# A change to a kernel

A Trainium2 kernel in Tile. Each change is traced through the code before it is run; then its result is given, and at the end why.

## The inputs

From the reference program:

~~~python
D_MODEL = 1024
BATCH = 1
SEQ = 1024
DEPTH = 1
CHUNK = 64
MEM_LEN = 256
CONV_DIM = D_MODEL
CONV_WIDTH = 3
SB_HEADS = 16
SB_HEAD_DIM = 64
SB_DIM = SB_HEADS * SB_HEAD_DIM
SB_BLOCK = 128
X_HEADS = 4
X_HEAD_DIM = 256
X_DIM = X_HEADS * X_HEAD_DIM
N_BRANCH = 3
D_FF = 4 * D_MODEL
EPS = 1e-6
IN_SPLITS = [CONV_DIM, CONV_DIM, CONV_DIM, SB_DIM, SB_DIM, SB_DIM, X_DIM, N_BRANCH * D_MODEL]
IN_COLS = int(sum(IN_SPLITS))
kernel_name = "hybrid_conv_stickbreaking_memxattn_block"
_drawn_inputs = setup_inputs
def setup_inputs(seed: int = 0) -> dict:
    key = jax.random.key(seed)
    ks = jax.random.split(key, 20)
    f32 = jnp.float32
    def nrm(k, shape, fan_in):
        return jax.random.normal(k, shape, f32) * (fan_in ** -0.5)
    def gain(k, shape):
        return 1.0 + 0.02 * jax.random.normal(k, shape, f32)
    L = DEPTH
    return {
        "x": jax.random.normal(ks[0], (BATCH, SEQ, D_MODEL), f32),
        "mem": jax.random.normal(ks[1], (BATCH, MEM_LEN, D_MODEL), f32),
        "g_mix": gain(ks[2], (L, D_MODEL)),
        "g_mem": gain(ks[3], (L, D_MODEL)),
        "w_in": nrm(ks[4], (L, D_MODEL, IN_COLS), D_MODEL),
        "conv_w": nrm(ks[5], (L, CONV_WIDTH, CONV_DIM), CONV_WIDTH),
        "w_conv_out": nrm(ks[6], (L, CONV_DIM, D_MODEL), CONV_DIM),
        "w_sb_out": nrm(ks[7], (L, SB_DIM, D_MODEL), SB_DIM),
        "q_norm_g": gain(ks[8], (L, X_HEAD_DIM)),
        "k_norm_g": gain(ks[9], (L, X_HEAD_DIM)),
        "w_mem_kv": nrm(ks[10], (L, D_MODEL, 2 * X_DIM), D_MODEL),
        "w_x_out": nrm(ks[11], (L, X_DIM, D_MODEL), X_DIM),
        "w_out": nrm(ks[12], (L, D_MODEL, D_MODEL), D_MODEL),
        "g_mlp": gain(ks[13], (L, D_MODEL)),
        "w_up": nrm(ks[14], (L, D_MODEL, D_FF), D_MODEL),
        "w_down": nrm(ks[15], (L, D_FF, D_MODEL), D_FF),
    }
def setup_inputs(seed=0):
    import zlib
    import numpy as np
    out = dict(_drawn_inputs(seed))
    spreads = {}
    factors = {'g_mix': 2.896, 'g_mem': 8.0, 'q_norm_g': 8.0, 'k_norm_g': 8.0, 'g_mlp': 12.154}
    for name, (base, spread) in spreads.items():
        noise = np.random.default_rng([zlib.crc32(name.encode()), seed]).standard_normal(out[name].shape)
        drawn = base * np.exp(spread * noise) if base else spread * noise
        out[name] = __import__('jax').numpy.asarray(drawn.astype(out[name].dtype))
    for name, factor in factors.items():
        out[name] = (out[name] * factor).astype(out[name].dtype)
    return out
~~~

## The kernel

This version passes the check below. Parts that the changes do not touch are left out, as marked.

~~~python
from contextlib import ExitStack
import numpy as np
import concourse.bass as bass
import concourse.tile as tile
from concourse import mybir
from concourse.masks import make_identity
from concourse._compat import with_exitstack
F32 = mybir.dt.float32
F32R = mybir.dt.float32r
AF = mybir.ActivationFunctionType
ALU = mybir.AluOpType
AX = mybir.AxisListType
P = 128
T = 1024
D = 1024
M = 256
KT = D // P
NPAIR = 8
NXH = 4
NM = M // P
FF = 4096
NQ = 4
EPS = 1e-6
C_CONV, C_GMIX, C_GMEM, C_GMLP, C_GQ, C_GK, C_N = 0, 24, 32, 40, 48, 50, 52
CT_H, CT_B, CT_C, CT_Q, CT_K, CT_XQ, CT_G = 0, 8, 16, 24, 32, 48, 56
N_PAGES = 40
def f32v(ap):
    return ap.bitcast(F32)
@with_exitstack
def block_kernel(ctx, tc, x, mem, small, w_in, w_v, w_kv, w_co, w_so, w_xo, w_out, w_up, w_dn, out):
    nc = tc.nc
    const = ctx.enter_context(tc.tile_pool(name="const", bufs=1))
    rawp = ctx.enter_context(tc.tile_pool(name="rawp", bufs=4))
    whlp = ctx.enter_context(tc.tile_pool(name="whlp", bufs=3))
    pgp = ctx.enter_context(tc.tile_pool(name="pgp", bufs=N_PAGES))
    stp = ctx.enter_context(tc.tile_pool(name="stp", bufs=8))
    hpp = ctx.enter_context(tc.tile_pool(name="hpp", bufs=3))
    ps_d = ctx.enter_context(tc.tile_pool(name="ps_d", bufs=3, space=bass.MemoryType.PSUM))
    ps_z = ctx.enter_context(tc.tile_pool(name="ps_z", bufs=2, space=bass.MemoryType.PSUM))
    ps_t = ctx.enter_context(tc.tile_pool(name="ps_t", bufs=2, space=bass.MemoryType.PSUM))
    ps_o = ctx.enter_context(tc.tile_pool(name="ps_o", bufs=1, space=bass.MemoryType.PSUM))
    dram = ctx.enter_context(tc.tile_pool(name="dram", bufs=1, space=bass.MemoryType.DRAM))
    uid = [0]
    def nm(s):
        uid[0] += 1
        return f"{s}_{uid[0]}"
    def page(dt=F32R, shape=(P, 1024)):
        return pgp.tile(list(shape), dt, tag="pg", name=nm("pg"))
    def stat(n):
        return stp.tile([P, n], F32, tag=f"st{n}", name=nm("st"))
    def pd():
        return ps_d.tile([P, 512], F32, tag="d", name=nm("d"))
    def pz():
        return ps_z.tile([P, 512], F32, tag="z", name=nm("z"))
    def pt():
        return ps_t.tile([P, 512], F32, tag="t", name=nm("t"))
    def po():
        return ps_o.tile([P, 512], F32, tag="o", name=nm("o"))
    def load(src):
        raw = rawp.tile([P, 1024], F32, tag="raw", name=nm("raw"))
        nc.sync.dma_start(out=raw, in_=src)
        return raw
    pin = [True]
    def split_w(raw, hl):
        a = nc.scalar.copy(hl[0], raw)
        b = nc.vector.tensor_tensor(out=hl[1], in0=raw, in1=f32v(hl[0]), op=ALU.subtract)
        if pin[0]:
            tc.keep_in_program_order(a)
            tc.keep_in_program_order(b)
    def halves(raw, paged=False):
        if paged:
            hl = (page(), page())
        else:
            w = whlp.tile([P, 2, 1024], F32R, tag="whl", name=nm("whl"))
            hl = (w[:, 0, :], w[:, 1, :])
        split_w(raw, hl)
        return hl
    def unit(src, paged=False):
        return halves(load(src), paged)
    def split(src, hi, lo, scale=None):
        if scale is None:
            nc.scalar.copy(hi, src)
            nc.vector.tensor_tensor(out=lo, in0=src, in1=f32v(hi), op=ALU.subtract)
        else:
            nc.scalar.activation(hi, src, AF.Copy, scale=scale)
            nc.vector.scalar_tensor_tensor(
                out=lo, in0=src, scalar=scale, in1=f32v(hi), op0=ALU.mult, op1=ALU.subtract
            )
    def mm3(ps, pairs):
        n = len(pairs)
        for i, ((ah, al), (bh, bl)) in enumerate(pairs):
            nc.tensor.matmul(ps, lhsT=ah, rhs=bh, start=i == 0, stop=False)
            nc.tensor.matmul(ps, lhsT=ah, rhs=bl, start=False, stop=False)
            nc.tensor.matmul(ps, lhsT=al, rhs=bh, start=False, stop=i == n - 1)
    def cut(hl, a, b):
        return (hl[0][:, a:b], hl[1][:, a:b])
    ident = const.tile([P, P], F32, name="ident")
    make_identity(nc, ident)
    sm = const.tile([P, C_N], F32, name="sm")
    nc.sync.dma_start(out=sm, in_=small)
    mhalf = const.tile([P, 8], F32, name="mhalf")
    nc.vector.memset(mhalf, -0.5)
    ones = const.tile([P, 1], F32, name="ones")
    nc.vector.memset(ones, 1.0)
    zero = const.tile([P, 1], F32, name="zero")
    nc.vector.memset(zero, 0.0)
    def rstd(ss, n, dim):
        a = stat(n)
        nc.vector.tensor_scalar(
            out=a, in0=ss, scalar1=1.0 / dim, scalar2=EPS, op0=ALU.mult, op1=ALU.add
        )
        r = stat(n)
        nc.gpsimd.tensor_tensor(out=r, in0=a, in1=mhalf[:, 0:n], op=ALU.pow)
        return r
    def normed(src):
        ss = stat(1)
        xn = page(F32)
        nc.scalar.activation(xn, src, AF.Square, accum_out=ss)
        r = rstd(ss, 1, D)
        nc.vector.tensor_scalar_mul(xn, src, r)
        return xn
    def load_rows(src, r0, n):
        tiles = []
        for i in range(n):
            t = page(F32)
            nc.sync.dma_start(out=t, in_=src[r0 + i * P : r0 + (i + 1) * P, :])
            tiles.append(t)
        return tiles
    def norm_transpose(rows, dst, gcol):
        n = len(rows) * P
        for k in range(KT):
            tp = pt()
            for i, r in enumerate(rows):
                nc.tensor.transpose(tp[:, i * P : (i + 1) * P], r[:, k * P : (k + 1) * P], ident)
            hi, lo = dst(k)
            split(tp[:, 0:n], hi, lo, scale=sm[:, gcol + k : gcol + k + 1])
            yield
    def run(gen):
        for _ in gen:
            pass
    def chain(*gens):
        for g in gens:
            yield from g
    def fill(gen, n):
        for _ in range(n):
            next(gen, None)
    def weave(a, b, n=1):
        for _ in a:
            fill(b, n)
        run(b)
    def mm3_steps(ps, pairs, cuts=2):
        n = len(pairs)
        for i, ((ah, al), (bh, bl)) in enumerate(pairs):
            nc.tensor.matmul(ps, lhsT=ah, rhs=bh, start=i == 0, stop=False)
            nc.tensor.matmul(ps, lhsT=ah, rhs=bl, start=False, stop=False)
            nc.tensor.matmul(ps, lhsT=al, rhs=bh, start=False, stop=i == n - 1)
            if (i + 1) % (n // cuts) == 0:
                yield
    def project_steps(w, th, done, cuts=2):
        ps = pd()
        yield from mm3_steps(
            ps, [(cut(w, k * P, (k + 1) * P), hx(k, th)) for k in range(KT)], cuts
        )
        done(ps)
    def project(w, th):
        got = []
        for _ in project_steps(w, th, got.append):
            pass
        return got[0]
    order = tc.keep_in_program_order
    def vec(out, a, op, b):
        order(nc.vector.tensor_tensor(out=out, in0=a, in1=b, op=op))
    def act(out, in_, f=AF.Copy, **kw):
        order(nc.scalar.activation(out, in_, f, **kw))
    def flat(t):
        return t.rearrange("p a b -> p (a b)")
    def pair(dt=F32):
        return page(dt, (P, 2, 512))
    def split_o(src, hi, lo):
        act(hi, src)
        vec(lo, src, ALU.subtract, f32v(hi))
    def split_pair(t):
        hi, lo = pair(F32R), pair(F32R)
        split_o(flat(t), flat(hi), flat(lo))
        return [(hi[:, j, :], lo[:, j, :]) for j in range(2)]
    def whl_pair(src):
        w = whlp.tile([P, 2, 1024], F32R, tag="whl", name=nm("whl"))
        split_o(src, w[:, 0, :], w[:, 1, :])
        return [cut((w[:, 0, :], w[:, 1, :]), j * 512, j * 512 + 512) for j in range(2)]
    def chain_mm(ps, a, b, first=False, last=False):
        n = len(a)
        for i, ((ah, al), (bh, bl)) in enumerate(zip(a, b)):
            go = dict(skip_group_check=not first)
            m_ = nc.tensor.matmul(ps, lhsT=ah, rhs=bh, start=first and i == 0, stop=False, **go)
            if i == 0:
                order(m_)
            nc.tensor.matmul(ps, lhsT=ah, rhs=bl, start=False, stop=False, **go)
            nc.tensor.matmul(ps, lhsT=al, rhs=bh, start=False, stop=i == n - 1, **go)
    class Seconds:
        def __init__(self, gcol, keep=None):
            self.gcol, self.keep = gcol, keep
            self.h = {n: [None] * 4 for n in ("11", "21", "12", "22", "t1", "t2", "t3", "t4")}
            self.raw, self.new, self.p22 = [None] * 4, [None] * 4, None
        def tile(self, rows, k, dst):
            tp = pt()
            for i, r in enumerate(rows):
                nc.tensor.transpose(tp[:, i * P : (i + 1) * P], r[:, k * P : (k + 1) * P], ident)
            nc.scalar.activation(dst, tp, AF.Copy, scale=sm[:, self.gcol + k : self.gcol + k + 1])
        def first(self, rows):
            for kk in range(4):
                raw = self.raw[kk] = pair()
                for j in range(2):
                    self.tile(rows, kk + 4 * j, raw[:, j, :])
                    yield
                hi, lo = pair(F32R), pair(F32R)
                split(flat(raw), flat(hi), flat(lo))
                self.h["11"][kk], self.h["21"][kk] = ((hi[:, j, :], lo[:, j, :]) for j in range(2))
        def second_a(self, rows, kk):
            r0, r1, ta = self.raw[kk], pair(), pair()
            for j in range(2):
                self.tile(rows, kk + 4 * j, r1[:, j, :])
            if self.keep:
                nc.gpsimd.dma_start(out=self.keep[kk // 2][:, kk % 2, :], in_=r1[:, 0, :])
            vec(ta[:, 0, :], r1[:, 0, :], ALU.subtract, r0[:, 0, :])
            vec(ta[:, 1, :], r1[:, 1, :], ALU.subtract, ta[:, 0, :])
            self.h["t1"][kk], self.h["t2"][kk] = split_pair(ta)
            vec(r0[:, 0, :], r1[:, 1, :], ALU.subtract, r1[:, 0, :])
            vec(r0[:, 1, :], r0[:, 1, :], ALU.subtract, ta[:, 1, :])
            self.new[kk] = r1
        def second_b(self, kk):
            self.h["t3"][kk], self.h["t4"][kk] = split_pair(self.raw[kk])
            if kk % 2 == 0:
                self.p22 = pair(F32R), pair(F32R)
            j = kk % 2
            self.h["22"][kk] = tuple(t_[:, j, :] for t_ in self.p22)
            split_o(self.new[kk][:, 1, :], *self.h["22"][kk])
    def col4(w):
        return [cut(w, kk * P, kk * P + P) for kk in range(4)]
    class Unit:
        def __init__(self, s1, s2, sec):
            self.s1_, self.s2_, self.h = s1, s2, sec.h
        def load(self):
            self.r1 = load(self.s1_)
            self.r2 = load(self.s2_)
        def w1(self):
            self.a11, self.a12 = whl_pair(self.r1)
        def w2(self):
            self.sa = pair()
            a21, a22 = self.r2[:, 0:512], self.r2[:, 512:1024]
            vec(self.sa[:, 1, :], a21, ALU.add, a22)
            vec(self.sa[:, 0, :], self.sa[:, 1, :], ALU.subtract, self.r1[:, 0:512])
            self.s2, self.s1 = whl_pair(flat(self.sa))
        def w3(self):
            sb = pair()
            vec(sb[:, 0, :], self.r1[:, 0:512], ALU.subtract, self.r2[:, 0:512])
            vec(sb[:, 1, :], self.r1[:, 512:1024], ALU.subtract, self.sa[:, 0, :])
            self.s3, self.s4 = whl_pair(flat(sb))
        def w4(self):
            w = pair(F32R)
            self.a22 = (w[:, 0, :], w[:, 1, :])
            split_o(self.r2[:, 512:1024], *self.a22)
        def half(self):
            return hpp.tile([P, 512], F32, tag="hp", name=nm("xh"))
        def p1(self):
            self.a, self.x0 = pd(), self.half()
            chain_mm(self.a, col4(self.a11), self.h["11"], first=True)
            act(self.x0, self.a)
        def p2(self):
            c = pz()
            chain_mm(c, col4(self.a12), self.h["21"], first=True, last=True)
            vec(self.dst(0, 0), c, ALU.add, self.x0)
            self.post(0, 0)
        def p6(self):
            chain_mm(self.a, col4(self.s2), self.h["t2"])
            self.xu = pair()
            act(self.xu[:, 0, :], self.a)
        def p5(self):
            self.c = pz()
            chain_mm(self.c, col4(self.s1), self.h["t1"], first=True)
            act(self.xu[:, 1, :], self.c)
        def p7(self):
            chain_mm(self.a, col4(self.s3), self.h["t3"])
            vec(self.dst(1, 1), self.a, ALU.add, self.xu[:, 1, :])
            self.post(1, 1)
        def p3(self):
            chain_mm(self.c, col4(self.s4), self.h["22"], last=True)
            vec(self.dst(0, 1), self.c, ALU.add, self.xu[:, 0, :])
            self.post(0, 1)
        def p4(self):
            chain_mm(self.a, col4(self.a22), self.h["t4"], last=True)
            self.direct(self.a)
        tiles = None
        def dst(self, i, j):
            if self.tiles is None:
                self.tiles = [None, None]
            if self.tiles[i] is None:
                self.tiles[i] = pair()
            return self.tiles[i][:, j, :]
        def post(self, i, j):
            pass
        def direct(self, a):
            act(self.dst(1, 0), a)
        def fin(self):
            pass
    def drive(U, extra):
        extra = iter(extra)
        def ex():
            next(extra, lambda: None)()
        NU = len(U)
        U[0].load()
        U[1].load()
        U[0].w1()
        U[1].w1()
        for u in range(2):
            ex()
            U[u].p1()
            ex()
            U[u].p2()
            U[u].w2()
        for u in range(2):
            ex()
            U[u].p6()
            ex()
            U[u].p5()
        for u in range(NU):
            un = U[u]
            nx = U[u + 1] if u + 1 < NU else None
            if u == 0:
                un.w3()
            if u < 2:
                un.w4()
            else:
                un.p1()
                U[u - 1].fin()
                un.w3()
                un.p2()
                un.w4()
            if u + 2 < NU:
                U[u + 2].load()
            if u >= 2:
                un.p6()
                un.p5()
            if u >= 1 and nx:
                nx.w1()
            un.p7()
            if u == 0:
                nx.w3()
            elif nx:
                nx.w2()
            un.p3()
            un.p4()
            if u == 0:
                un.fin()
        U[NU - 1].fin()
    q_scr = [[dram.tile([P, 1024], F32, name=f"qscr_{h}_{d2}") for d2 in range(2)] for h in range(NXH)]
    u_scr = [dram.tile([P, 1024], F32, name=f"uscr_{c}") for c in range(KT)]
    kv_scr = [[dram.tile([P, 1024], F32, name=f"kvscr_{n}_{i}") for i in range(NM)] for n in range(2)]
    h12_scr = [dram.tile([P, 2, 512], F32, name=f"h12scr_{i}") for i in range(2)]
    sec_h = Seconds(C_GMIX, h12_scr)
    def hx(k, th):
        return sec_h.h[("11", "12", "21", "22")[2 * (k // 4) + th]][k % 4]
    kv_w = {}
    def kv_load(cg):
        kv_w[cg] = [load(w_kv[cg, kp]) for kp in range(2)]
    def kv_split(cg):
        kv_w[cg] = [halves(r, kp == 1) for kp, r in enumerate(kv_w[cg])]
    def kv(cg):
        us = kv_w.pop(cg)
        to = kn if cg < 4 else vr
        for i in range(NM):
            ps = pd()[:, 0:256]
            yield from mm3_steps(
                ps,
                [
                    (cut(mem_t[k], i * P, (i + 1) * P), cut(us[k // 4], (k % 4) * 256, (k % 4) * 256 + 256))
                    for k in range(KT)
                ],
                4,
            )
            c0 = (cg % 4) * 256
            nc.scalar.copy(to[i][:, c0 : c0 + 256], ps)
    def k_norm(i):
        ss = stat(4)
        junk = page(F32)
        for h in range(NXH):
            nc.scalar.activation(
                junk[:, h * 256 : h * 256 + 256],
                kn[i][:, h * 256 : h * 256 + 256],
                AF.Square,
                accum_out=ss[:, h : h + 1],
            )
        r = rstd(ss, 4, 256)
        for h in range(NXH):
            nc.vector.tensor_scalar_mul(
                kn[i][:, h * 256 : h * 256 + 256], kn[i][:, h * 256 : h * 256 + 256], r[:, h : h + 1]
            )
        nc.gpsimd.dma_start(out=kv_scr[0][i], in_=kn[i])
    mrows = load_rows(mem, 0, NM)
    kv_load(0)
    kv_load(1)
    xrows = load_rows(x, 0, 4)
    mts = [normed(t) for t in mrows]
    mnt = [(page(), page()) for _ in range(2)]
    mem_t = [cut(mnt[k // 4], (k % 4) * M, (k % 4 + 1) * M) for k in range(KT)]
    kv_split(0)
    run(norm_transpose(mts, lambda k: mem_t[k], C_GMEM))
    kv_split(1)
    kv_load(2)
    kn = [page(F32) for _ in range(NM)]
    run(kv(0))
    rows0 = [normed(t) for t in xrows]
    kv_load(3)
    run(kv(1))
    xrows = load_rows(x, 512, 4)
    kv_split(2)
    weave(sec_h.first(rows0), kv(2))
    kv_split(3)
    kv_load(4)
    rows1 = [normed(t) for t in xrows]
    run(kv(3))
    kv_load(5)
    for i in range(NM):
        k_norm(i)
    del kn
    vr = [page(F32) for _ in range(NM)]
    for kk in range(4):
        kv_split(4 + kk)
        steps = kv(4 + kk)
        fill(steps, 4)
        if kk + 6 < 8:
            kv_load(kk + 6)
        sec_h.second_a(rows1, kk)
        run(steps)
    for i in range(NM):
        nc.gpsimd.dma_start(out=kv_scr[1][i], in_=vr[i])
    pin[0] = False
    class QUnit(Unit):
        def __init__(self, h):
            super().__init__(w_in[CT_XQ + 2 * h], w_in[CT_XQ + 2 * h + 1], sec_h)
            self.to = q_scr[h]
        def fin(self):
            for i in range(2):
                nc.gpsimd.dma_start(out=self.to[i], in_=flat(self.tiles[i]))
    def tap(c, j):
        return sm[:, C_CONV + 3 * c + j : C_CONV + 3 * c + j + 1]
    def taps(c, prod, cv, act, stt):
        act(cv, prod, AF.Copy, scale=tap(c, 2))
        for j in (1, 2):
            stt(
                out=cv[:, j:1024],
                in0=prod[:, 0 : 1024 - j],
                scalar=tap(c, 2 - j),
                in1=cv[:, j:1024],
                op0=ALU.mult,
                op1=ALU.add,
            )
    class HUnit(Unit):
        def __init__(self, c):
            super().__init__(w_in[CT_H + c], w_in[CT_H + c + 1], sec_h)
    class CUnit(Unit):
        def __init__(self, c, hu):
            super().__init__(w_in[CT_C + c], w_in[CT_C + c + 1], sec_h)
            self.c0, self.hu = c, hu
        def fin(self):
            self.cv = []
            for i in range(2):
                prod = flat(self.tiles[i])
                vec(prod, prod, ALU.mult, flat(self.hu.tiles[i]))
                cv = flat(self.hu.tiles[i])
                taps(self.c0 + i, prod, cv, act, lambda **kw: order(nc.vector.scalar_tensor_tensor(**kw)))
                self.cv.append(cv)
            self.tiles = self.hu.tiles = None
    class BUnit(Unit):
        def __init__(self, c, cu):
            super().__init__(w_in[CT_B + c], w_in[CT_B + c + 1], sec_h)
            self.c0, self.cu = c, cu
        def fin(self):
            for i in range(2):
                b = flat(self.tiles[i])
                vec(b, b, ALU.mult, self.cu.cv[i])
                nc.gpsimd.dma_start(out=u_scr[self.c0 + i], in_=b)
            self.cu.cv = self.tiles = None
    units = [QUnit(h) for h in range(NXH)]
    for c in range(2, KT, 2):
        hu = HUnit(c)
        cu = CUnit(c, hu)
        units += [hu, cu, BUnit(c, cu)]
    drive(units, [lambda kk=kk: sec_h.second_b(kk) for kk in range(4)])
    h12 = [load(t.rearrange("p a b -> p (a b)")) for t in h12_scr]
    kn = [page(F32) for _ in range(NM)]
    for i in range(NM):
        nc.sync.dma_start(out=kn[i], in_=kv_scr[0][i])
    for kk in range(4):
        if kk % 2 == 0:
            p12 = pair(F32R), pair(F32R)
        j = kk % 2
        sec_h.h["12"][kk] = tuple(t_[:, j, :] for t_ in p12)
        split_o(h12[kk // 2][:, j * 512 : j * 512 + 512], *sec_h.h["12"][kk])
    o_scr = [
        [dram.tile([P, 1024], F32, name=f"oscr_{b}_{k}") for k in range(KT)] for b in range(2)
    ]
    g_scr = [
        [dram.tile([P, 1024], F32, name=f"gscr_{b}_{k}") for k in range(KT)] for b in range(3)
    ]
    v_scr = [dram.tile([P, 4, 1024], F32, name=f"vscr_{c}") for c in range(2)]
    kx_t = [(page(), page()) for _ in range(2)]
    def kx(h, d2):
        dt_ = 2 * h + d2
        return cut(kx_t[dt_ // 4], (dt_ % 4) * M, (dt_ % 4 + 1) * M)
    def k_transpose():
        for dp in range(4):
            tp = pt()
            for d2 in range(2):
                for i in range(NM):
                    nc.tensor.transpose(
                        tp[:, d2 * M + i * P : d2 * M + (i + 1) * P],
# ... lines 517 to 520 left out
            for d2 in range(2):
                hi, lo = kx(dp, d2)
                split(tp[:, d2 * M : d2 * M + M], hi, lo, scale=sm[:, C_GK + d2 : C_GK + d2 + 1])
            yield
    def xq_load(h):
        return {"raw": [load(q_scr[h][d2]) for d2 in range(2)]}
    def xq_split(st):
        st["q"] = [(page(), page()) for _ in range(2)]
        sq = [page(F32) for _ in range(2)]
        for d2 in range(2):
            raw = st["raw"][d2]
            nc.scalar.activation(sq[d2], raw, AF.Square)
            split(raw, *st["q"][d2], scale=sm[:, C_GQ + d2 : C_GQ + d2 + 1])
        nc.gpsimd.tensor_tensor(out=sq[0], in0=sq[0], in1=sq[1], op=ALU.add)
        st["sq"] = sq[0]
    def xq_scale(st):
        sq = st["sq"]
        pss = pt()
        for t in range(8):
            nc.tensor.matmul(
                pss[:, t : t + 1], lhsT=sq[:, t * P : (t + 1) * P], rhs=ones, start=True, stop=True
            )
        r = rstd(pss[:, 0:8], 8, 256)
        st["sc"], st["nsc"] = stat(8), stat(8)
        nc.vector.tensor_scalar_mul(st["sc"], r, 1.0 / 16.0)
        nc.vector.tensor_scalar_mul(st["nsc"], r, -1.0 / 16.0)
    def x_scores(h, st, th):
        q, sc, nsc = st["q"], st["sc"], st["nsc"]
        p = page(F32, (P, 4, M))
        for tp2 in range(2):
            ps = pz()
            for t2 in range(2):
                t = 4 * th + 2 * tp2 + t2
# ... lines 554 to 577 left out
    def x_transpose(p):
        pT = (page(), page())
        for i in range(NM):
            tp = pt()
            for t4 in range(4):
                nc.tensor.transpose(tp[:, t4 * P : (t4 + 1) * P], p[:, t4, i * P : (i + 1) * P], ident)
            split(tp, pT[0][:, i * 512 : i * 512 + 512], pT[1][:, i * 512 : i * 512 + 512])
        return pT
    def x_values(h, th, pT):
        for d2 in range(2):
            ps = pd()
            c0 = h * 256 + d2 * P
            mm3(ps, [(cut(vx[i], c0, c0 + P), cut(pT, i * 512, i * 512 + 512)) for i in range(NM)])
            ob = hpp.tile([P, 512], F32, tag="hp", name=nm("ox"))
            nc.scalar.copy(ob, ps)
            nc.gpsimd.dma_start(out=o_scr[1][2 * h + d2][:, th * 512 : th * 512 + 512], in_=ob)
    def v_steps():
        us = [unit(w_v[0, kp], True) for kp in range(4)]
        for cg in range(2):
            un = []
            for j in range(8):
                if cg == 0 and j >= 4:
                    un.append(unit(w_v[1, j - 4], True))
                ps = pd()
                yield from mm3_steps(
                    ps,
# ... lines 604 to 611 left out
                vv = hpp.tile([P, 512], F32, tag="hp", name=nm("vv"))
                nc.scalar.copy(vv, ps)
                nc.gpsimd.dma_start(
                    out=v_scr[cg][:, :, j * P : (j + 1) * P], in_=vv.rearrange("p (a e) -> p a e", a=4)
                )
            us = un
    A, B = slice(0, 64), slice(64, 128)
    def sb_qk(p, st):
        ka, kb, la, lb = page(), page(), page(), page()
        w = unit(w_in[CT_K + p])
        for th in range(2):
            s = slice(th * 512, th * 512 + 512)
            def done(ps):
                nc.scalar.copy(ka[A, s], ps[A])
                nc.scalar.copy(kb[B, s], ps[B])
                nc.vector.tensor_tensor(out=la[A, s], in0=ps[A], in1=f32v(ka[A, s]), op=ALU.subtract)
                nc.vector.tensor_tensor(out=lb[B, s], in0=ps[B], in1=f32v(kb[B, s]), op=ALU.subtract)
            yield from project_steps(w, th, done)
# ... lines 630 to 633 left out
        for th in range(2):
            s = slice(th * 512, th * 512 + 512)
            def done(ps):
                nc.scalar.copy(qa[A, s], ps[A])
                nc.scalar.copy(qb[B, s], ps[B])
                nc.vector.tensor_tensor(out=qa[B, s], in0=ps[A], in1=f32v(qa[A, s]), op=ALU.subtract)
                nc.vector.tensor_tensor(out=qb[A, s], in0=ps[B], in1=f32v(qb[B, s]), op=ALU.subtract)
            yield from project_steps(w, th, done)
        st.update(q=(qa, qb), k=(ka, kb), kl=(la, lb))
    def sb_v(p):
        raw = load(v_scr[p // 4][:, p % 4, :])
        v = []
        for jh in range(2):
            vt = page(F32R, (P, 4, 2, P))
            to = vt.rearrange("p j h e -> p (j h) e")
            src = raw[:, jh * 512 : jh * 512 + 512].rearrange("p (a e) -> p a e", a=8)
            split(src, to[:, :, 0:64], to[:, :, 64:128])
            v.append(vt)
        return v
    ROWS = ((A, B), (B, A))
    def sb_weights(st, hd, i):
        q, kh, kl = st["q"][hd], st["k"][hd], st["kl"][hd]
        W = (i + 1) * P
        be, eo = page(F32), page(F32)
# ... lines 658 to 696 left out
    def sb_values(st, hd, g, aT):
# ... lines 698 to 710 left out
        tmp = hpp.tile([P, 512], F32, tag="hp", name=nm("tmp"))
# ... lines 712 to 716 left out
    def gate_steps(b, d):
        w = unit(w_in[CT_G + 8 * b + d])
        g = page(F32)
        for th in range(2):
            yield from project_steps(
                w,
                th,
                lambda ps: nc.scalar.activation(g[:, th * 512 : th * 512 + 512], ps, AF.Sigmoid),
            )
        nc.gpsimd.dma_start(out=g_scr[b][d], in_=g)
    u0 = []
    def conv_steps(c):
# ... lines 729 to 745 left out
        for th in range(2):
            s = slice(th * 512, th * 512 + 512)
            def done(ps):
                nc.vector.tensor_tensor(out=cv[:, s], in0=ps, in1=cv[:, s], op=ALU.mult)
                if c == 0:
                    split(cv[:, s], u0[0][0][:, s], u0[0][1][:, s])
                else:
                    nc.gpsimd.dma_start(out=u_scr[c][:, s], in_=cv[:, s])
# ... lines 754 to 758 left out
    vr = [load(kv_scr[1][i]) for i in range(NM)]
# ... lines 760 to 771 left out
        p1 = x_scores(h, st0, 1)
# ... lines 773 to 787 left out
    def flush(n):
        while todo and todo[0][0] <= step[0] - n:
            todo.pop(0)[1]()
    step = [0]
    u = []
    for p in range(NPAIR):
        st, nxt = nxt, {}
        st.update(p=p)
# ... lines 796 to 806 left out
        for hd in range(2):
            aT = {}
            for i in range(8):
                be = sb_weights(st, hd, i)
                if hd == 0 and i == 0:
                    st["v"] = sb_v(p)
                def tail_t(st=st, hd=hd, i=i, be=be, aT=aT):
                    if "o" not in st:
                        st["o"] = page(F32)
                    if i % 2 == 0:
                        aT[i // 2] = [page(F32R, (P, 2, 2, 256)) for _ in range(i // 2 + 1)]
                    sb_transpose(be, i, aT[i // 2])
                todo.append((step[0] + 2, tail_t))
                if i % 2:
                    todo.append((step[0] + 3, lambda st=st, hd=hd, g=i // 2, aT=aT: sb_values(st, hd, g, aT.pop(g))))
                seen += weight[i]
                goal = nfill * seen // total
                half = (goal - used + 1) // 2
                fill(more, half)
                todo.sort(key=lambda e: e[0])
                flush(0)
                fill(more, goal - used - half)
                used = goal
                step[0] += 1
                if p == NPAIR - 1 and hd == 1 and i in (3, 5, 6, 7):
                    u.append(unit(u_scr[1 + len(u)], True))
        if p + 1 < NPAIR:
            run(more)
    while todo:
        todo.pop(0)[1]()
        fill(more, 1)
    while len(u) < KT - 1:
        u.append(unit(u_scr[1 + len(u)], True))
    run(more)
    u = u0 + u
    m = []
# ... lines 843 to 845 left out
    for b, wsrc in ((0, w_co), (1, w_so), (2, w_xo)):
        ob, ob_next = ob_next, []
        for d in range(KT):
            if b < 2:
                ob_next.append(unit(o_scr[b][d], True))
            if b == 0:
                m.append(page(F32))
            if b == 2 and d >= 6:
                wo.append(unit(w_out[0, d - 6], True))
            g = load(g_scr[b][d])
            w = unit(wsrc[d])
            for th in range(2):
                s = slice(th * 512, th * 512 + 512)
                ps = pd()
                mm3(ps, [(cut(w, k * P, (k + 1) * P), cut(ob[k], th * 512, th * 512 + 512)) for k in range(KT)])
                if b == 0:
                    nc.vector.tensor_tensor(out=m[d][:, s], in0=ps, in1=g[:, s], op=ALU.mult)
                else:
                    nc.vector.tensor_tensor(out=g[:, s], in0=ps, in1=g[:, s], op=ALU.mult)
                    nc.vector.tensor_tensor(out=m[d][:, s], in0=m[d][:, s], in1=g[:, s], op=ALU.add)
                if b == 2:
                    t_ = page(F32R, (P, 2, 512))
                    mT[d, th] = (t_[:, 0, :], t_[:, 1, :])
                    split(m[d][:, s], t_[:, 0, :], t_[:, 1, :])
    acc = [None] * 8
    rows = []
    sec_f = Seconds(C_GMLP)
    x_scr = [dram.tile([P, 1024], F32, name=f"xscr_{t}") for t in range(8)]
    f_scr = {
        (n, q): dram.tile([P, 4, 512], F32, name=f"fscr_{n}_{q}")
# ... lines 876 to 878 left out
    for ch in range(2):
        s = slice(ch * 512, ch * 512 + 512)
        while len(wo) < 4 * ch + 4:
            wo.append(unit(w_out[ch, len(wo) - 4 * ch], True))
        for t in range(8):
            th, i = t // 4, t % 4
            if ch == 0:
                acc[t] = page(F32)
                nc.sync.dma_start(out=acc[t], in_=x[t * P : (t + 1) * P, :])
            ps = pd()
            steps = mm3_steps(
                ps,
                [
# ... lines 892 to 895 left out
            )
            if ch == 1 and t == 5:
                more = sec_f.first(rows[0:4])
            if ch == 1 and t >= 5:
                for _ in steps:
                    fill(more, 1)
            run(steps)
            nc.vector.tensor_tensor(out=acc[t][:, s], in0=ps, in1=acc[t][:, s], op=ALU.add)
            if ch == 1:
                rows.append(normed(acc[t]))
                nc.gpsimd.dma_start(out=x_scr[t], in_=acc[t])
    run(more)
    class FUnit(Unit):
        def __init__(self, u):
            super().__init__(w_up[u], w_up[16 + u], sec_f)
            self.u = u
        def post(self, i, j):
            t_ = self.dst(i, j)
            act(t_, t_, AF.Relu)
            act(t_, t_, AF.Square)
        def direct(self, a):
            t_ = self.dst(1, 0)
            act(t_, a, AF.Relu)
            act(t_, t_, AF.Square)
        def fin(self):
            (fa, fb), fc = self.tiles, pair()
            self.put("11", fa[:, 0, :])
            self.put("22", fb[:, 1, :])
            vec(fc[:, 0, :], fa[:, 1, :], ALU.add, fb[:, 1, :])
            vec(fc[:, 1, :], fc[:, 0, :], ALU.subtract, fa[:, 0, :])
            self.put("s1", fc[:, 0, :])
            self.put("s2", fc[:, 1, :])
            vec(fa[:, 1, :], fa[:, 0, :], ALU.subtract, fa[:, 1, :])
            self.put("s3", fa[:, 1, :])
            self.put("12", fb[:, 0, :])
            s4 = self.half()
            vec(s4, fb[:, 0, :], ALU.subtract, fc[:, 1, :])
            self.put("s4", s4)
        def put(self, n, t_):
            nc.gpsimd.dma_start(out=f_scr[n, self.u // 4][:, self.u % 4, :], in_=t_)
    late = rows[4:8]
    drive(
        [FUnit(u) for u in range(16)],
        [lambda kk=kk: sec_f.second_a(late, kk) for kk in range(4)]
        + [lambda kk=kk: sec_f.second_b(kk) for kk in range(4)],
    )
    NAMES = ("11", "s1", "s2", "s4", "s3", "12", "22")
    TO = ((0, 0), (4, 1), (0, 1), (0, 1), (4, 1), (0, 0), (4, 0))
    PARTS = 7 * NQ
    blk, raws, fst, sec, tt = {}, {}, {}, {}, {}
    def block(q, kh, dh):
        got = []
        for kp in range(2):
            t_ = pair()
            nc.sync.dma_start(out=flat(t_), in_=w_dn[kh, dh, q, kp])
            got.append(t_)
        blk[q, kh, dh] = got
    def fetch(n):
        q, j = divmod(n, 7)
        if j == 0:
            block(q, 0, 0)
        raws[n] = [
            load(f_scr[NAMES[j], q][:, 2 * kp : 2 * kp + 2, :].rearrange("p a b -> p (a b)")) for kp in range(2)
        ]
        if j == 1:
            block(q, 0, 1)
        if j == 2:
            block(q, 1, 1)
        if j == 5:
            block(q, 1, 0)
    def prep(n, kp):
        q, j = divmod(n, 7)
        b = {c: blk[q, c // 10 - 1, c % 10 - 1][kp] for c in (11, 12, 21, 22) if (q, c // 10 - 1, c % 10 - 1) in blk}
        if j == 1:
            tt[q, kp] = pair()
        t_ = tt.get((q, kp))
        if j == 1:
            vec(flat(t_), flat(b[12]), ALU.subtract, flat(b[11]))
        elif j == 2:
            vec(flat(t_), flat(b[22]), ALU.subtract, flat(t_))
        elif j == 4:
            vec(flat(b[12]), flat(b[22]), ALU.subtract, flat(b[12]))
        elif j == 6:
            vec(flat(t_), flat(b[21]), ALU.subtract, flat(t_))
        src = {0: b.get(11), 1: t_, 2: t_, 3: b.get(22), 4: b.get(12), 5: b.get(21), 6: t_}[j]
        sec.setdefault(n, []).extend(split_pair(src))
        fst.setdefault(n, []).extend(whl_pair(raws[n][kp]) if kp == 0 else split_pair(raws[n][kp].rearrange("p (a b) -> p a b", a=2)))
    fetch(0)
    fetch(1)
    prep(0, 0)
    prep(0, 1)
    for t in range(8):
        acc[t] = page(F32)
        nc.gpsimd.dma_start(out=acc[t], in_=x_scr[t])
    for n in range(PARTS):
        q, j = divmod(n, 7)
        if n + 2 < PARTS:
            fetch(n + 2)
        if j == 0:
            banks_a = [pd(), pd(), pd(), po()]
        if j in (1, 5):
            banks_c = [pz(), pz(), pt(), pt()]
        banks = banks_a if j in (0, 2, 4, 6) else banks_c
        t0, dh = TO[j]
        s = slice(dh * 512, dh * 512 + 512)
        for i in range(4):
            chain_mm(
                banks[i],
                [cut(hl, i * P, i * P + P) for hl in fst[n]],
                sec[n],
                first=j in (0, 1, 5),
                last=j in (3, 5, 6),
            )
            if n + 1 < PARTS and i % 2 == 0:
                prep(n + 1, i // 2)
            vec(acc[t0 + i][:, s], banks[i], ALU.add, acc[t0 + i][:, s])
            if q == NQ - 1 and j >= 3:
                nc.sync.dma_start(out=out[(t0 + i) * P : (t0 + i + 1) * P, s], in_=acc[t0 + i][:, s])
def _layout(i):
    def cols(w):
        return w.reshape(8, P, -1, P).transpose(2, 1, 0, 3).reshape(-1, P, 1024)
    def rows(w, cg, n=2):
        return w.reshape(8 // n, n, P, cg, 1024 // n).transpose(3, 0, 2, 1, 4).reshape(cg, 8 // n, P, 1024)
    def per_part(v):
        return v.reshape(-1, P).T
# ... lines 1021 to 1042 left out
def kernel(**inputs):
    import concourse.bacc as _bacc
    from concourse.bass_utils import run_bass_kernel_spmd as _run
    nc = _bacc.Bacc("TRN2", target_bir_lowering=False, num_devices=1)
    arrays, args = {}, []
    for name, v in _layout(inputs).items():
        v = np.ascontiguousarray(v)
        arrays[f"in_{name}"] = v
        args.append(
            nc.dram_tensor(f"in_{name}", v.shape, mybir.dt.from_np(v.dtype), kind="ExternalInput").ap()
        )
    args.append(nc.dram_tensor("out_0", (T, D), F32, kind="ExternalOutput").ap())
# ... lines 1055 to 1059 left out
~~~

## The check

Each version is built for the chip and then run in the instruction-level simulator with its race detector on. The run must end, and the outputs must be finite and agree with the reference within bounds. A version can fail by a data race, a semaphore race, a deadlock, NaN or inf, wrong values, a read of memory that it has not written, or a refusal by the build. The simulator fills memory that was never written with NaN and refuses most reads of bytes that still belong to an earlier tile. Tile gives a tile its slot at its first write; tiles of one tag take their slots in the order in which the code first writes them, while other ready work may be reordered; a deadlock over slots is found when the kernel is built.

## Change 1, to the kernel above

~~~diff
--- before.py
+++ after.py
@@ -176,9 +176,15 @@
         return t.rearrange("p a b -> p (a b)")
     def pair(dt=F32):
         return page(dt, (P, 2, 512))
+    owed = []
+    def settle():
+        while owed:
+            lo, src, hi = owed.pop(0)
+            vec(lo, src, ALU.subtract, f32v(hi))
     def split_o(src, hi, lo):
         act(hi, src)
-        vec(lo, src, ALU.subtract, f32v(hi))
+        settle()
+        owed.append((lo, src, hi))
     def split_pair(t):
         hi, lo = pair(F32R), pair(F32R)
         split_o(flat(t), flat(hi), flat(lo))
@@ -189,6 +195,7 @@
         return [cut((w[:, 0, :], w[:, 1, :]), j * 512, j * 512 + 512) for j in range(2)]
     def chain_mm(ps, a, b, first=False, last=False):
         n = len(a)
+        settle()
         for i, ((ah, al), (bh, bl)) in enumerate(zip(a, b)):
             go = dict(skip_group_check=not first)
             m_ = nc.tensor.matmul(ps, lhsT=ah, rhs=bh, start=first and i == 0, stop=False, **go)
@@ -302,56 +309,54 @@
             act(self.dst(1, 0), a)
         def fin(self):
             pass
-    def drive(U, extra):
-        extra = iter(extra)
-        def ex():
-            next(extra, lambda: None)()
+    def drive(U, hooks, late=None):
         NU = len(U)
-        U[0].load()
-        U[1].load()
-        U[0].w1()
-        U[1].w1()
-        for u in range(2):
-            ex()
-            U[u].p1()
-            ex()
-            U[u].p2()
-            U[u].w2()
-        for u in range(2):
-            ex()
-            U[u].p6()
-            ex()
-            U[u].p5()
-        for u in range(NU):
+        pairs = [(1, u) for u in range(4)] + [(2, 0), (2, 1), (3, 0), (3, 1)]
+        for u in range(2, NU):
+            pairs += [(k, u) for k in ((1, 2, 3) if u >= 4 else (2, 3))]
+        def prep(n):
+            if n < len(pairs):
+                k, u = pairs[n]
+                getattr(U[u], f"w{k}")()
+        def hook(n, i):
+            hooks.get((n, i), lambda: None)()
+        for u in range(4):
+            U[u].r1 = load(U[u].s1_)
+        for n in range(2):
+            prep(n)
+        hook(-1, 0)
+        done = None
+        for n, (k, u) in enumerate(pairs):
             un = U[u]
-            nx = U[u + 1] if u + 1 < NU else None
-            if u == 0:
-                un.w3()
-            if u < 2:
-                un.w4()
-            else:
-                un.p1()
-                U[u - 1].fin()
-                un.w3()
-                un.p2()
-                un.w4()
-            if u + 2 < NU:
-                U[u + 2].load()
-            if u >= 2:
-                un.p6()
-                un.p5()
-            if u >= 1 and nx:
-                nx.w1()
-            un.p7()
-            if u == 0:
-                nx.w3()
-            elif nx:
-                nx.w2()
-            un.p3()
-            un.p4()
-            if u == 0:
-                un.fin()
-        U[NU - 1].fin()
+            first, second = ((un.p1, un.p2), (un.p6, un.p5), (un.p7, un.p3))[k - 1]
+            final = n == len(pairs) - 1
+            if final and late:
+                late(0)
+            first()
+            prep(n + 2)
+            if n == 1:
+                U[0].load()
+            if n + 1 < len(pairs) and pairs[n + 1][0] == 3:
+                v = pairs[n + 1][1]
+                U[v].w4()
+                if v + 2 < NU:
+                    U[v + 2].load()
+            hook(n, 0)
+            if n == 2:
+                U[1].load()
+            if final and late:
+                late(1)
+            second()
+            if done:
+                done.fin()
+                done = None
+            hook(n, 1)
+            if k == 3:
+                if final and late:
+                    late(2)
+                un.p4()
+                done = un
+        done.fin()
     q_scr = [[dram.tile([P, 1024], F32, name=f"qscr_{h}_{d2}") for d2 in range(2)] for h in range(NXH)]
     u_scr = [dram.tile([P, 1024], F32, name=f"uscr_{c}") for c in range(KT)]
     kv_scr = [[dram.tile([P, 1024], F32, name=f"kvscr_{n}_{i}") for i in range(NM)] for n in range(2)]
@@ -418,22 +423,21 @@
     kv_load(4)
     rows1 = [normed(t) for t in xrows]
     run(kv(3))
-    kv_load(5)
     for i in range(NM):
         k_norm(i)
     del kn
     vr = [page(F32) for _ in range(NM)]
-    for kk in range(4):
-        kv_split(4 + kk)
-        steps = kv(4 + kk)
-        fill(steps, 4)
-        if kk + 6 < 8:
-            kv_load(kk + 6)
-        sec_h.second_a(rows1, kk)
-        run(steps)
-    for i in range(NM):
-        nc.gpsimd.dma_start(out=kv_scr[1][i], in_=vr[i])
-    pin[0] = False
+    kv_split(4)
+    run(kv(4))
+    def kv_late(cg):
+        kv_split(cg)
+        if cg + 1 < 8:
+            kv_load(cg + 1)
+        run(kv(cg))
+        if cg == 7:
+            for i in range(NM):
+                nc.gpsimd.dma_start(out=kv_scr[1][i], in_=vr[i])
+            pin[0] = False
     class QUnit(Unit):
         def __init__(self, h):
             super().__init__(w_in[CT_XQ + 2 * h], w_in[CT_XQ + 2 * h + 1], sec_h)
@@ -485,7 +489,17 @@
         hu = HUnit(c)
         cu = CUnit(c, hu)
         units += [hu, cu, BUnit(c, cu)]
-    drive(units, [lambda kk=kk: sec_h.second_b(kk) for kk in range(4)])
+    def a_(kk, cg=None):
+        def go():
+            sec_h.second_a(rows1, kk)
+            if cg:
+                kv_late(cg)
+        return go
+    def b_(sec, kk):
+        return lambda: sec.second_b(kk)
+    hooks = {(-1, 0): lambda: kv_load(5), (0, 1): a_(0, 5), (1, 0): a_(1), (1, 1): a_(2, 6), (2, 0): a_(3), (2, 1): lambda: kv_late(7)}
+    hooks.update({(4 + kk // 2, kk % 2): b_(sec_h, kk) for kk in range(4)})
+    drive(units, hooks)
     h12 = [load(t.rearrange("p a b -> p (a b)")) for t in h12_scr]
     kn = [page(F32) for _ in range(NM)]
     for i in range(NM):
@@ -934,11 +948,10 @@
         def put(self, n, t_):
             nc.gpsimd.dma_start(out=f_scr[n, self.u // 4][:, self.u % 4, :], in_=t_)
     late = rows[4:8]
-    drive(
-        [FUnit(u) for u in range(16)],
-        [lambda kk=kk: sec_f.second_a(late, kk) for kk in range(4)]
-        + [lambda kk=kk: sec_f.second_b(kk) for kk in range(4)],
-    )
+    hooks = {
+        at: lambda kk=kk: sec_f.second_a(late, kk) for kk, at in enumerate(((0, 1), (1, 0), (1, 1), (2, 0)))
+    }
+    hooks.update({(4 + kk // 2, kk % 2): b_(sec_f, kk) for kk in range(4)})
     NAMES = ("11", "s1", "s2", "s4", "s3", "12", "22")
     TO = ((0, 0), (4, 1), (0, 1), (0, 1), (4, 1), (0, 0), (4, 0))
     PARTS = 7 * NQ
@@ -969,6 +982,7 @@
         if j == 1:
             tt[q, kp] = pair()
         t_ = tt.get((q, kp))
+        settle()
         if j == 1:
             vec(flat(t_), flat(b[12]), ALU.subtract, flat(b[11]))
         elif j == 2:
@@ -980,10 +994,13 @@
         src = {0: b.get(11), 1: t_, 2: t_, 3: b.get(22), 4: b.get(12), 5: b.get(21), 6: t_}[j]
         sec.setdefault(n, []).extend(split_pair(src))
         fst.setdefault(n, []).extend(whl_pair(raws[n][kp]) if kp == 0 else split_pair(raws[n][kp].rearrange("p (a b) -> p a b", a=2)))
-    fetch(0)
-    fetch(1)
-    prep(0, 0)
-    prep(0, 1)
+    def ahead(i):
+        if i == 0:
+            fetch(0)
+            fetch(1)
+        else:
+            prep(0, i - 1)
+    drive([FUnit(u) for u in range(16)], hooks, ahead)
     for t in range(8):
         acc[t] = page(F32)
         nc.gpsimd.dma_start(out=acc[t], in_=x_scr[t])
~~~

### Trace

1. Hunks in order.
- `split_o` issues `act(hi, src)` at once and defers the `lo` subtract into `owed`. `settle()` issues it at the next `split_o`, `chain_mm` or down-projection `prep`.
- `chain_mm` starts with `settle()`.
- `drive` is rewritten around `pairs`. It preloads four `r1` tiles (tag `raw`, pool `rawp`, bufs=4). It touches `whl` (bufs=3), `pg` (40), `hp`, `d` and `z`.
- `kv_load(5)` moves into a hook of its own, and the kv 5..7 loop moves into `kv_late`, called from hooks.
- Hook tables for `sec_h` and `sec_f` are added.
- Down-projection `prep` gains `settle()`.
- `fetch(0)`, `fetch(1)` and `prep(0,·)` move into `ahead`, called in the last trip of the second `drive`.

2. Deferred `lo`: is any `lo` read before it is issued? Every reader in `Unit` goes through `chain_mm`, which settles first. After the first `drive`, the "12" loop ends on `split_o` for kk=3 with one item owed: `lo` of `sec_h.h["12"][3]`. Its readers `project_steps`/`mm3_steps` (through `hx(3, 1)`) do not settle. The first code after that loop and the definitions lies in lines 754 to 758, which are left out. Whether a `split_o` comes first cannot be read. This is a possible unwritten read, and it comes after the first `drive`.

3. Is `src` overwritten before the owed subtract? In `second_a`, `split_pair(ta)` defers a read of `ta`. The lines after it write only `r0`, so `ta` is intact. In `w3` the source `sb` is fresh. In down-projection `prep`, `vec(flat(t_), ...)` rewrites `t_`, and the added `settle()` precedes it. The owed `fst` item is the `raws` read. These close.

4. Order of `pairs` for NU = 4 + 9 = 13: n0..3 are (1,0)..(1,3), n4 (2,0), n5 (2,1), n6 (3,0), n7 (3,1), n8 (2,2), n9 (3,2), n10 (2,3), n11 (3,3), n12 (1,4), and so on. `prep(n+2)` at n=2 is `U0.w2`, which needs `r2`, and `U[0].load()` ran at n=1. At n=3 `U1.w2` follows the load at n=2. `U[2].load()` comes at n=5 and `U2.w2` at n=6. The names exist in time. `t1`/`t2` for kk=3 are made at hook (2,0), before `p6` at n=4. `t3`, `t4` and "22" are made at hooks (4,0)..(5,1), before n=6.

5. Slots of `raw` (4). Writes in code order: R0..R3 are `U[0..3].r1`. At that point kv(4)'s two raws were already split and are free.
- R0 is read by `U0.w1` (prep 0). `act` is issued and `lo` is owed, then settled inside `U1.w1`. `U[0].load()` later rebinds `r1`, so R0's last reader is that subtract.
- R1's `lo` is settled in `p1` at n=0.
- Hook (-1,0), `kv_load(5)`, writes R4 and R5, which take the slots of R0 and R1.
- R2 is read at n=0 by `prep(2)`, with `lo` settled at `p2`.
- R3 is read at n=1 by `prep(3)`.

6. Slots of `whl` (3). W0 belongs to U0 and is read by `p1` and `p2` at n=0. W1 belongs to U1 and is read at n=1. W2 belongs to U2, is written at n=0 and is read at n=2. Hook (0,1) runs `second_a(0)`, then `kv_late(5)`. `kv_split(5)` writes Wk5 (kp=0 is unpaged) into W0's slot, which is free after `U0.p2`. `kv_load(6)` writes R6 and R7: R6 takes R2's slot or the slot of a split kv5 raw. R3 stays live, so R3, R6 and R7 are held and one slot is free. `kv(5)` reads Wk5 on the PE.

7. n=1. `U1.p1` runs, then `prep(3)` writes W3. Live are W1 (still needed by `p2`), W2 and Wk5. Wk5 frees after kv(5), which is earlier in the code, so W3 fits. R3's `lo` is owed. Next comes `U[0].load()`, which writes R8 and R9. R6 and R7 are held until `kv_split(6)` at hook (1,1). R8 takes the free slot. R9 needs R3's slot, which frees when the owed subtract is issued inside `second_a(1)`. That subtract depends on nothing behind R9, so it frees. Now R6, R7, R8 and R9 fill all four slots.

8. Hook (1,1), `kv_late(6)`. `kv_split(6)` writes Wk6 into W1's slot after `U1.p2`, and frees R6 and R7. `kv_load(7)` writes R10 and R11 into those slots. Live are R8, R9, R10 and R11. R8 (`U0.r1`) is last read by `U0.w3` at n=4. R9 (`U0.r2`) is last read by `U0.w4` at n=5. R10 and R11 are read by `kv_split(7)` at hook (2,1).

9. n=2. `U2.p1` runs, then `prep(4)` = `U0.w2` writes W4. Live are W2, W3 and Wk6. Wk6 frees after kv(6), so W4 fits. After hook (2,0), `U[1].load()` writes R12 and R13, and both need R10/R11 freed by `kv_split(7)`, which is later in the code. Can that split run without R12/R13? It writes Wk7, the next `whl` write after W4, which needs W2's slot. W2 frees after `U2.p2`. `U2.p2` is a matmul chain plus a `vec`, with no dependence on R12. The kp=1 half goes to pages. The loads are on the sync queue, and the kv7 loads precede them there. So the wait resolves if the scheduler holds the DMAs back. No cycle appears here.

10. n=3. `U3.p1` runs, then `prep(5)` = `U1.w2` writes W5. Live are W3 (until `U3.p2`), W4 (until n=4) and Wk7, which frees after kv(7). W5 fits. At n=4, after `p6`, `U0.w3` writes W6 into W3's slot. At n=5, `U1.w3` writes W7 into W4's slot. `U[2].load()` needs R8 (free) and R9, whose `w4` subtract is settled in hook (5,0). At n=6, `U2.w2` writes into W5's slot. `U[3].load()` needs R12 (free) and R13 (freed by `U1.w4`). In steady state, three `whl` tiles rotate and `raw` closes the same way.

11. PSUM tag `d` (bufs=3). `p1` does `self.a = pd()`, and `self.a` is last used in `p4`. At n=0 U0.a is taken and held until `U0.p4` at n=6. At n=1 U1.a is held until n=7. At n=2 U2.a is held until n=9. kv(5) at (0,1) has two spare slots. kv(6) at (1,1) has one spare slot and rotates through it. Hook (2,1) runs `kv(7)`: `ps = pd()[:, 0:256]` needs a slot while U0.a, U1.a and U2.a hold all three. At n=3, `U3.p1` needs a fourth as well.

12. Can U0.a free first by reordering? `U0.p4` is a `chain_mm` whose first matmul is `order(m_)`, which places it in program order behind `U3.p1`'s first matmul. That matmul waits for a `d` slot. The `whl` tag closes the cycle independently. `U0.p7` needs W6, whose write follows Wk7 and W5 in tag order. W5 needs a slot among W3, W4 and Wk7, and W4 frees at `U0.p5`. W6 then needs W3 (read by `U3.p1`, blocked on `d`), Wk7 (read by kv(7), blocked on `d`) or W5, which frees after `U1.p5` if that could run ahead. The pinned order forbids it: `U0.p6`, `U1.p6` and `U1.p5` all sit behind the pinned `U3.p1` matmul, as do the ordered `act(self.x0, self.a)` and the later `act` lines. So step 12's second argument rests on the same pin, and the cycle stands: `U3.p1` waits for U0.a, and `U0.p4` waits behind `U3.p1`.

13. Remaining places. `self.x0` uses `hp` (3) and is freed in the same trip by `p2`. `z` holds U0.c and U1.c only from n=4 on: U0.c (n4 to n6) and U1.c (n5 to n7) fit in 2. The second `drive` has the same four-`d` opening. The `pg` total cannot be formed from the printed lines.

14. Weighing. Four live accumulators U0.a..U3.a in a three-slot pool, with the releasing matmuls pinned behind the waiting one, is certain on every schedule and is found when the kernel is built. It ranks above the owed "12" `lo` of step 2, which is only possible and would show only in simulation. The forecast is a deadlock over `d` slots at build.

Verdict before the run: it deadlocks (chance of passing: 3 in 100).

### Result

The version deadlocked.

~~~text
DeadlockException: Deadlock detected!
Tile d_199_1036 (needed by I-1037, InstMatmult from kernel.py::154) is waiting for a slot of tag 'd' of pool 'ps_d' (bufs=3); all of that tag's slots are held by d_138_700, d_156_819, d_182_965.
Tile raw_221_1196 (needed by I-1197, InstDMACopy from kernel.py::61) is waiting for a slot of tag 'raw' of pool 'rawp' (bufs=4); all of that tag's slots are held by raw_159_837, raw_160_839, raw_192_1009, raw_193_1011.
If the tiles on a line above must be live at the same time, raise bufs= for their tag or give some of them another tag.
  line 1072, in kernel: with tile.TileContext(nc) as tc:
~~~

## Trying a fix

Step 11 found it: `d_199_1036` is kv(7)'s bank at hook (2,1); U0.a, U1.a and U2.a are the holders, and U3.a lacks a bank too. `raw_221_1196` is `U[2].load()`, blocked behind. Supply `o` for U3.a, `z` for kv, and settle step 2's owed `lo`.

~~~diff
--- before.py
+++ after.py
@@ -269,6 +269,7 @@
         def half(self):
             return hpp.tile([P, 512], F32, tag="hp", name=nm("xh"))
+        bank = staticmethod(pd)
         def p1(self):
-            self.a, self.x0 = pd(), self.half()
+            self.a, self.x0 = self.bank(), self.half()
             chain_mm(self.a, col4(self.a11), self.h["11"], first=True)
             act(self.x0, self.a)
@@ -323,4 +324,5 @@
         for u in range(4):
             U[u].r1 = load(U[u].s1_)
+        U[3].bank = po
         for n in range(2):
             prep(n)
@@ -374,5 +376,5 @@
         to = kn if cg < 4 else vr
         for i in range(NM):
-            ps = pd()[:, 0:256]
+            ps = pz()[:, 0:256]
             yield from mm3_steps(
                 ps,
@@ -511,4 +513,5 @@
         sec_h.h["12"][kk] = tuple(t_[:, j, :] for t_ in p12)
         split_o(h12[kk // 2][:, j * 512 : j * 512 + 512], *sec_h.h["12"][kk])
+    settle()
     o_scr = [
         [dram.tile([P, 1024], F32, name=f"oscr_{b}_{k}") for k in range(KT)] for b in range(2)
~~~

U0.a to U2.a fill `d`, U3.a takes the idle `o`, and kv finishes in `z` before U0.c and U1.c need both slots; no PSUM bank is added. The loop's last `lo` is written before its readers. The main risk is `pg`: at n=6, 28 pages of halves, five of tiles, two `xu`, one `sa` and two of `a22` make 38. It fits, so a pass is likely. Chance of passing: 82 in 100.

The patched version passed the check.

The run confirms that `z`, `o` and the added `settle()` let the version build and pass; it was not run on a chip. The patch cures the fault for the check and keeps the whole change. `kv` now rotates through two banks instead of three, and `settle()` fixes where the last "12" subtract is issued. No run tested any hunk alone. The `bank` line in `drive` serves its second call as well.

## Why change 1 failed

The rule is that tiles of one tag which must be live together may not outnumber its `bufs`, where the instruction that frees a slot must come after one that waits for a slot, whether by a pin, by a data dependence or by the order of first writes within a tag. Here it comes from `ps_d` with `bufs=3` and from `order(m_)` in `chain_mm`. Before the change every `kv` ran before `drive`, which opened at most two `self.a` at a time, and `split_o` issued each `lo` at once.

On a chip. The build stops while the instructions are being ordered, so no program exists and nothing reaches a chip.

The trace in hindsight. Step 11 decided it. Steps 12 and 14 name `U3.p1` as the waiter; the message names `kv(7)`, and `U3.p1` queues behind it for the same tag.

Step 12's "The `whl` tag closes the cycle independently" is not shown there: the step rests that cycle on the pinned order, as it later concedes.

Step 9 is confirmed: `raw_192` and `raw_193` got slots. Step 2 rested on left-out lines. The patched version settles that owed `lo` right after the "12" loop; whether it would have failed without that line is not run.

Step 13 says the `pg` total cannot be formed. For the first `drive` it can be counted from printed lines, and at n=6 it comes to 38 of the 40 of `N_PAGES`.

To carry over. When a reordering opens more accumulators early or moves a PSUM user into a pipelined loop, list each tile of the tag from first write to last read, trip by trip, against `bufs`. Where the count exceeds `bufs`, check whether the releasing instruction must come after one that waits for a slot, by a pin, by a data dependence or by the order of first writes within a tag. When a write is deferred, check that each reader comes after a line that issues it.
